# A change to a kernel

A Trainium2 kernel in raw Bass. Each change is traced through the code before it is run; then its result is given, and at the end why.

## The inputs

From the reference program:

~~~python
D_MODEL = 1024
BATCH = 1
SEQ = 512
DEPTH = 2
CHUNK = 64
SB_HEADS = 4
SB_HEAD_DIM = 64
SB_BLOCK = 128
GDN_HEADS = 4
GDN_HEAD_DIM = 128
GDN_CONV = 4
SC_WIDTH = 256
SC_CONV = 3
D_FF = 2816
PLE_DIM = 256
LN_EPS = 1e-5
NORM_EPS = 1e-6
ALPHA = (2 * DEPTH) ** 0.25
BETA = (8 * DEPTH) ** -0.25
SB_WIDTH = SB_HEADS * SB_HEAD_DIM
GDN_WIDTH = GDN_HEADS * GDN_HEAD_DIM
MIX_WIDTH = SB_WIDTH + GDN_WIDTH + SC_WIDTH
OFF_SB = 3 * SB_WIDTH
OFF_GDN_QKV = OFF_SB + 3 * GDN_WIDTH
OFF_GDN_Z = OFF_GDN_QKV + GDN_WIDTH
OFF_GDN_A = OFF_GDN_Z + GDN_HEADS
OFF_GDN_B = OFF_GDN_A + GDN_HEADS
IN_COLS = OFF_GDN_B + 3 * SC_WIDTH
HEAD_DIM = 128
N_MEM_TOK = 256
MEM_HEADS = 4
MEM_W = MEM_HEADS * HEAD_DIM
A_GROUPS = ((128, 1), (512, 4), (2048, 16))
N_A_GROUPS = len(A_GROUPS)
A_HEADS = 8
A_W = A_HEADS * HEAD_DIM
B_Q_HEADS = 8
B_KV_HEADS = 2
B_GROUP = B_Q_HEADS // B_KV_HEADS
B_W = B_Q_HEADS * HEAD_DIM
B_KV_W = B_KV_HEADS * HEAD_DIM
MIX_W = A_W
BRANCH_W = MIX_W + MEM_W
def setup_inputs(seed=0):
    out = dict(first_inputs(seed))
    for name, value in second_inputs(seed + 1).items():
        if name != "x":
            out[name + "_2"] = value
    return out
def setup_inputs(seed=0):
    import zlib
    import numpy as np
    out = dict(_drawn_inputs(seed))
    spreads = {}
    factors = {'gdn_norm_w': 8.0,
     'ple_b_gate': 8.0,
     'norm_g_2': 8.0,
     'mem_norm_g_2': 8.0,
     'mem_qn_g_2': 8.0,
     'mem_kn_g_2': 8.0,
     'qn_a_2': 8.0,
     'kn_a_2': 8.0,
     'qn_b_2': 8.0,
     'kn_b_2': 8.0}
    for name, (base, spread) in spreads.items():
        noise = np.random.default_rng([zlib.crc32(name.encode()), seed]).standard_normal(out[name].shape)
        drawn = base * np.exp(spread * noise) if base else spread * noise
        out[name] = __import__('jax').numpy.asarray(drawn.astype(out[name].dtype))
    for name, factor in factors.items():
        out[name] = (out[name] * factor).astype(out[name].dtype)
    return out
~~~

## The kernel

This version passes the check below. Parts that the changes do not touch are left out, as marked.

~~~python
from collections import namedtuple
from contextlib import ExitStack, contextmanager
import numpy as np
import concourse.bass as bass
from concourse import mybir
P = 128
S = 512
D = 1024
DC = D // P
DEPTH = 2
FF = 2816
FFC = FF // P
# ... lines 13 to 74 left out
    at, u = {}, 0
# ... lines 76 to 85 left out
BASE = unit_bases()
def build(nc, T):
    g = Chip()
    with ExitStack() as ctx:
        at = [(nc.sbuf_base + 31) // 32 * 32]
# ... lines 91 to 97 left out
        g.raw, _ = place("raw", (P, RING, UNIT), F32)
        g.wh, _ = place("w_hi", (P, RING, UNIT), F32R)
        g.wl, _ = place("w_lo", (P, RING, UNIT), F32R)
        g.Y, _ = place("Y", (P, DC, S), F32)
        g.XH, _ = place("x_hi", (P, DC, S), F32R)
        g.XL, _ = place("x_lo", (P, DC, S), F32R)
        g.T, squares = place("T", (P, 7, S), F32)
        g.SQ, _ = place("square_parts", (P, 2, S), F32R, squares)
        g.vec, _ = place("vec", (P, N_VEC), F32)
        g.mat, _ = place("mat", (P, N_MAT, P), F32)
        g.small, _ = place("small", (P, 16, 16), F32)
        g.ones, _ = place("ones_r", (P, P), F32R)
        g.suffix, _ = place("suffix_r", (P, P), F32R)
        arena = at[0]
        g.HH, _ = place("h_hi", (P, FFC, S), F32R)
        g.HL, _ = place("h_lo", (P, FFC, S), F32R)
        assert at[0] <= nc.sbuf_usable_end, (at[0], nc.sbuf_usable_end)
        end = at[0]
        def over(name, shape, dt, kib):
            t, off = place(name, shape, dt, arena + kib * 1024)
            assert off + int(np.prod(shape[1:])) * (2 if dt == BF16 else 4) <= end, name
            return t
        g.CV = over("conv_qkv", (P, 12, S), F32, 0)
        g.PR = over("proj_rest", (P, 16, S), F32, 24)
        g.AB = over("ab", (P, S), F32, 56)
        g.VT = over("sb_v_tok", (P, 4, 256), F32, 58)
        g.ZS = over("sb_z", (P, 2, 1280), F32, 62)
        g.SP = over("sb_softplus", (P, 2, 1280), F32, 72)
        g.SPL = over("sb_softplus_lo", (P, 2, 1280), F32R, 72)
        g.SPH = over("sb_softplus_hi", (P, 1280), F32R, 82)
        g.M = over("delta_m", (P, 4, S), F32, 32)
        g.E = over("delta_e", (P, 4, S), F32, 40)
        g.DD = over("delta_d", (P, 4, 2 * P), F32, 52)
        g.XS = over("delta_x", (P, 2, 2, P), F32, 56)
        g.EA = over("delta_ea", (P, 2, 2 * P), F32, 58)
        g.C = over("delta_c", (P, 2, S), F32, 60)
        g.QKM = over("delta_qk", (P, 4, S), F32, 64)
        g.KD = over("delta_k", (P, 4, S), F32, 72)
        g.EG = over("delta_eg", (P, 4, S), F32, 80)
        g.ST = over("delta_state", (P, 2, S), F32, 32)
        g.SD = over("delta_decayed", (P, S), F32, 60)
        g.VN = over("delta_vnew", (P, S), F32, 36)
        g.TM = over("delta_tmp", (P, S), F32, 38)
        g.PT_ = over("ple_p", (P, 2, S), F32, 0)
        g.PH = over("ple_hi", (P, 2, S), F32R, 4)
        g.PL = over("ple_lo", (P, 2, S), F32R, 8)
        g.PP = over("ple_proj", (P, 2, S), F32, 12)
        g.VV = over("v_tok", (P, 3, 4, S), F32, 0)
        g.QR = over("qk", (P, 2, 6, S), F32, 24)
        g.O = over("o", (P, 12, S), F32, 48)
        g.MASK = over("masks", (P, NT, 768), BF16, 72)
        g.ROPE = over("rope", (P, 2, S), F32, 78)
        g.RS = over("rstd", (P, 2, S), F32, 82)
        g.TR = over("rope_partner", (P, S), F32, 86)
        g.OH = over("o_hi", (P, 12, S), F32R, 0)
        g.OL = over("o_lo", (P, 12, S), F32R, 24)
        g.MEM = over("mem", (P, DC, N_MEM), F32, 60)
        g.NH = tuple(over(f"norm_hi{i}", (P, DC, N_MEM), F32R, k) for i, k in enumerate((68, 24)))
        g.NL = tuple(over(f"norm_lo{i}", (P, DC, N_MEM), F32R, k) for i, k in enumerate((76, 32)))
        g.MH = over("mem_hi", (P, DC, N_MEM), F32R, 56)
        g.ML = over("mem_lo", (P, DC, N_MEM), F32R, 64)
        g.MK = over("mem_k", (P, 4, N_MEM), F32, 48)
        g.MV = over("mem_v", (P, 2, S), F32, 52)
        g.MQ = over("mem_q", (P, 4, S), F32, 56)
        g.G = over("gate", (P, 12, S), F32, 24)
        g.OHM = over("mem_o_hi", (P, 4, S), F32R, 72)
        g.BV = over("b_v", (P, 4, 256), F32, 0)
        g.BK = over("b_k", (P, 2, S), F32, 4)
        g.BQ = over("b_q", (P, 8, S), F32, 8)
        g.ps = ctx.enter_context(nc.psum_tensor("ps", [P, 8, S], F32))
# ... lines 168 to 174 stand in the diff
            ab_t gates_in gates_out g_done gcol_mm gcol_done ug_done gb_mm eg_done kd_in so_done egc_done
            xzero_done ea_done dec_in dec_out kk_mm m_done kt_done kd_done vt_done vb_done c_done xmat_done xcopy_done ymat_done turn_done dcopy_done
            e_done qdec_done ks_done r_done vn_mm vn_done o_mm ogate_done ds_mm s_done osq_done oss_mm osr_done
            value_mm rope_read memhi_done memlo_done qraw_done qsq_done sqhi_done sqlo_done ones_done qss_mm qrs_done qk_done vcopy_done
            s_mm smax_done p_done pn_done pt_mm ptc_done o_mm2 o_done gate_done silu_g_done gout_done ohi_done olo_done proj_copied
            sort_in sort_out rms_done""".split()
        g.s = namedtuple("Semaphores", names)(*(ctx.enter_context(nc.semaphore(n)) for n in names))
        g.x_landed = [ctx.enter_context(nc.semaphore(f"x_landed{j}")) for j in range(DC)]
        g.raw_landed = [ctx.enter_context(nc.semaphore(f"raw_landed{i}")) for i in range(RING)]
        block = ctx.enter_context(nc.Block())
        block.sync(lambda sp: sync_program(nc, sp, g, T))
        block.gpsimd(lambda pool: pool_program(nc, pool, g, T))
        block.scalar(lambda act: act_program(nc, act, g, T))
        block.vector(lambda dve: dve_program(nc, dve, g, T))
        block.tensor(lambda pe: pe_program(nc, pe, g, T))
Unit = namedtuple("Unit", "kind u t r mid")
Sum = namedtuple("Sum", "r width")
Pair = namedtuple("Pair", "r")
Group = namedtuple("Group", "e0 n k")
R_MEM, E_MEM, ARENA_LANDED = (0, 56), (0, 48), (2, 3)
R_A, E_A, R_B, E_B = 8, 16, 64, 64
V_MEM, V_A, V_B = (0, 26), 2, 28
N_TILES_ATT = (48, 96)
LAST_GROUPS = (Group(E_MEM[1], 48, 49), Group(E_MEM[1], 48, 50))
OUT_ORDER = (tuple(range(12)), (8, 9, 10, 11, 0, 1, 2, 3, 4, 5, 6, 7))
AHEAD, AHEAD_GATE = 4, 4
OUT_BANKS = (0, 1, 2, 3, 6, 7, 4, 5)
def ahead_of(op):
    return op.t - AHEAD_GATE if isinstance(op, Unit) and op.kind == "gate" and op.t >= AHEAD_GATE else None
def out_hi(g, i, t):
    return g.OHM[:, t, :] if i and t < AHEAD else g.OH[:, t, :]
def silu_count(i, t):
    return 12 * i + t + 1 - (AHEAD if i else 0)
def memory_rest(i, groups):
    u0, r0 = BASE["AB"][i], R_MEM[i]
    ops = [Pair(r0)] + [Unit("mem_k", u0 + 4 + t, t, r0 + t, None) for t in range(2, 4)] + [Pair(r0 + 2)]
    for t in range(4):
        mid = groups.pop(0) if t >= 2 and groups else None
        ops.append(Unit("mem_q", u0 + 8 + t, t, r0 + 4 + t, mid))
        if t >= 1 and groups:
            ops.append(groups.pop(0))
        ops.append(Sum(r0 + 4 + t, S))
    return ops
def plan_a():
    groups = [Group(0, 16, k) for k in range(18)]
    ops = memory_rest(0, [])
    u = BASE["A"] + U_MEM
    for half in range(2):
        for t in range(12):
            mid = None
            if half and t in (1, 2, 3) and groups:
                mid = groups.pop(0)
            ops.append(Unit("a_v", u, 12 * half + t, None, mid))
            u += 1
            if groups:
                ops.append(groups.pop(0))
        for hd in range(4):
            for t in range(6):
                r = R_A + 24 * half + 6 * hd + t
                ops.append(Unit("a_qk", u, t, r, None))
                u += 1
                if groups and (hd == 0 or t in (1, 2, 4, 5)):
                    ops.append(groups.pop(0))
                ops.append(Sum(r, S))
            if hd == 0:
                groups = [Group(E_A + 16 * half, 16, k) for k in range(18)]
    for t in range(12):
        ops.append(Unit("gate", u, t, None, None))
# ... lines 243 to 246 left out
def plan_b():
    groups = [Group(E_MEM[1], 48, k) for k in range(51)]
    ops = memory_rest(1, groups)
    u = BASE["B"] + U_MEM
# ... lines 251 to 282 left out
    at = 1024 + S * (e % 3)
# ... lines 284 to 291 left out
    return g.RS[:, r % 2, 0:width] if width == N_MEM else g.ps[:, 2, :]
FAST = (R_MEM[0] + 7, R_A + 23, R_B + 1)
def parts(r):
    return r + 1 - sum(f <= r for f in FAST)
def square_cols(r, width):
    return slice(r % 2 * N_MEM, r % 2 * N_MEM + N_MEM) if width == N_MEM else slice(0, width)
def normed(g, r):
    if r in range(R_MEM[0], R_MEM[0] + 8) or r in range(R_MEM[1], R_MEM[1] + 8):
        t = r % 8
        return g.MK[:, t, :] if t < 4 else g.MQ[:, t - 4, :]
    if r < R_MEM[1]:
        return g.QR[:, (r - R_A) // 6 % 2, (r - R_A) % 6, :]
    return g.BK[:, r - R_B, :] if r < R_B + 2 else g.BQ[:, r - R_B - 2, :]
V_SB, V_CONV, V_SC, V_Z = 1, 7, 19, 25
SB_START, SB_STEP = 5, 4
V_VT, V_GATES, V_SBO = 7, 8, 24
V_QKN, V_DECAY, V_TURN = 20, 23, 25
OUT_BANK = (5, 6, 7, 3)
def qk_tiles(v):
    return range(3 * (v - V_QKN), min(3 * (v - V_QKN) + 3, 8)) if V_QKN <= v < V_DECAY else ()
def mix_bank(v):
    return v % 4 if v < SB_START else 3 + (v - SB_START) % 3
def sb_head(v, lag):
    h, rest = divmod(v - SB_START - lag, SB_STEP)
    return h if rest == 0 and 0 <= h < HEADS else None
def sb_out(g, t):
    return g.T[:, (6, 0)[t], :]
SB_OFF = (0, 512, 1024, 896)
SB_LEN = (512, 384, 256, 128)
def mixer_norm(l):
    return 4 * l + 1
def blocks(x, lev, side):
    return x.rearrange("p (q two b) -> p q two b", two=2, b=2 ** lev)[:, :, side, :]
def packed(x, lev):
    return x.rearrange("p (q b) -> p q b", b=2 ** lev)
SUMS = DC - 1
HALF = S // 2
HALVES = (slice(0, HALF), slice(HALF, S))
LAST = DC - 1
def late(n):
    return (6, 7) if n % 2 else (7,)
def early(n):
    return DC - len(late(n))
EARLY_AT = [sum(early(m) for m in range(n)) for n in range(9)]
LATE_AT = [sum(2 * len(late(m)) for m in range(n)) for n in range(9)]
SUM_AT = [sum(8 if m % 2 else 7 for m in range(n)) for n in range(9)]
SQ_AT = [sum(10 if m % 2 else 9 for m in range(n)) for n in range(9)]
Y_TAIL = EARLY_AT[8]
def y_early(n, j):
    return EARLY_AT[n] + j + 1
def y_late(n, half, j):
    return LATE_AT[n] + half * len(late(n)) + late(n).index(j) + 1
def summed(n, j, half=0):
    return SUM_AT[n] + j + 1 + (half if j in late(n) else 0)
def squared(n, j, half=0):
    return SQ_AT[n] + j + 1 + (half * len(late(n)) if j in late(n) else 0)
def stat(n, half, which):
    return 4 * n + 2 * half + which + 1
def by_half(n, half, j):
    return 16 * n + 8 * half + j + 1
def x_split(q, half, j):
    return j + 1 if q == 0 else 8 + 16 * (q - 1) + 8 * half + j + 1
LATE_BANK = {0: {(7, 0): 7, (7, 1): 3}, 1: {(6, 0): 7, (7, 0): 4, (6, 1): 3, (7, 1): 5},
             3: {(6, 0): 2, (7, 0): 3, (6, 1): 4, (7, 1): 5}}
STAT_BANK = {0: (4, 7), 1: (6, 3), 3: (6, 4)}
SLOT_BANK = {0: (5, 6), 1: (4, 7), 3: (7, 3)}
def norm_kind(n):
    return n % 4 if n % 2 else 0
# ... lines 360 to 365 stand in the diff
X_PARTS = (HALVES, (slice(0, S),))
X_EARLY = (0, 4)
SQUARE_SLOTS = ((2, 3, 4, 0, 1), (2, 3, 4))
VALUE_BANK = ((1, 5), (6, 7))
def rms_bank(g, i, part):
    if i == 0:
        return g.ps[:, 2, HALVES[part]], norm_bank(g, 7, part)[1], (norm_slot(g, 7, 0), norm_slot(g, 7, 1))
    return g.ps[:, 2, :], g.ps[:, 3, :], (g.ps[:, 4, :], g.ps[:, 5, :])
def key_out(g, i, t):
    return g.ps[:, 0, t * N_MEM:(t + 1) * N_MEM] if i == 0 else g.ps[:, t, 0:N_MEM]
def rms_square(g, i, part, j):
    return g.T[:, SQUARE_SLOTS[i][j % len(SQUARE_SLOTS[i])], X_PARTS[i][part]]
def rsq(i, part, j):
    return 16 * i + 8 * part + j + 1
def rsum(i, part, j):
    return 16 * i + 8 * part + j + 1 if i == 0 else 16 + j - 2
def gate_unit(u0, j):
    return u0 + j + (0, 0, 0, 1, 1, 2, 2, 2)[j]
PROJ_UNIT = (3, 6)
def sync_program(nc, sp, g, T):
    s = g.s
    w = T["weights"]
    def load(k, u, wait):
        src = w[u, :, :]
        if wait is not None:
            sp.wait_ge(s.lo_ready, wait)
        sp.dma_start(g.raw[:, k, :], src).then_inc(g.raw_landed[k], 16)
    for u in range(RING):
        load(u, u, None)
        for j in range(4 * u, 4 * u + 4) if u < 2 else ():
            sp.dma_start(g.Y[:, j, :], T["x_t"][:, j, :]).then_inc(g.x_landed[j], 16)
    sp.dma_start(g.vec[:, :], T["vecs"]).then_inc(s.const_landed, 16)
    sp.dma_start(g.mat[:, :, :], T["mats"]).then_inc(s.const_landed, 16)
    sp.dma_start(g.MEM[:, :, :], T["mem_t"]).then_inc(s.mem_landed, 16)
    with sp.Fori(1, N_UNITS // RING) as i:
        for k in range(RING):
            src = w[bass.ds(sp.snap(i * RING + k), 1), :, :].rearrange("a p n -> p (a n)")
            sp.wait_ge(s.lo_ready, i * RING + (k - RING + 1))
            sp.dma_start(g.raw[:, k, :], src).then_inc(g.raw_landed[k], 16)
    for u in range(N_UNITS // RING * RING, N_UNITS):
        load(u % RING, u, u - RING + 1)
    for n, j in enumerate(OUT_BANKS):
        sp.wait_ge(s.y_done, Y_TAIL + 8 + n + 1)
        sp.dma_start(T["out"][:, j, :], g.Y[:, j, :]).then_inc(s.out_landed, 16)
    sp.wait_ge(s.out_landed, 16 * DC)
def pool_program(nc, pool, g, T):
    s = g.s
    def low(k, ready):
        pool.wait_ge(s.hi_ready, ready)
        for part in (slice(0, UNIT // 2), slice(UNIT // 2, UNIT)):
            ins = pool.tensor_tensor(g.wl[:, k, part], g.raw[:, k, part], g.wh[:, k, part], ALU.subtract)
        ins.then_inc(s.lo_ready, 1)
    def low_many(u0, u1):
        u = u0
        while u < u1:
            loops = (u1 - u) // RING if u % RING == 0 else 0
            if loops > 1:
                with pool.Fori(u // RING, u // RING + loops) as i:
                    for k in range(RING):
                        low(k, i * RING + (k + 1))
                u += loops * RING
# ... lines 427 to 438 stand in the diff
            pool.wait_ge(s.eg_done, 4 * m + n + 1)
            pool.wait_ge(s.kk_mm, 4 * m + n + 1)
# ... lines 441 to 446 stand in the diff
            at = BASE["AB"][i] + (8, 6)[i]
            square_low(R_MEM[i] + r, N_MEM)
        for op in PLANS[i]:
            if isinstance(op, Unit) and op.r is not None and op.r not in FAST:
                low_many(at, op.u + 4)
                at = op.u + 4
                square_low(op.r, N_MEM if op.kind == "mem_k" else S)
    low_many(at, N_UNITS)
def act_program(nc, act, g, T):
    s, ps, flat = g.s, g.ps, g.flat
    link = Link(act, s.act_link)
    fn = nc.scalar.activation
    eps_ffn, eps_ln, eps_rms, one = (g.small[:, 15, k:k + 1] for k in range(4))
    def vec(name, k, n=1):
        return g.vec[:, VEC[name][0] + k:VEC[name][0] + k + n]
    def log_exp_tables():
        act.preload_act_table_set("natural_log_exp_and_others")
    def hi(u0, i=0):
        k = u0 % RING
        if u0 >= N_UNITS:
            return
        act.wait_ge(g.raw_landed[k], i * 16 + 16 * (u0 // RING + 1))
        if u0 >= RING:
            act.wait_ge(s.unit_done, i * RING + (u0 - RING + 1))
        fn(g.wh[:, k, :], g.raw[:, k, :], ACT.Copy).then_inc(s.hi_ready, 1)
    def hi_many(u0, n):
        loops = n // RING
        if loops > 1:
            with act.Fori(0, loops) as i:
                for k in range(RING):
                    hi(u0 + RING + k, i)
        else:
            loops = 0
        for k in range(loops * RING, n):
            hi(u0 + RING + k)
    def square(n, j, half=None):
        cols = slice(0, S) if half is None else HALVES[half]
        if j >= 2:
            act.wait_ge(s.sqsum_done, summed(n, j - 2))
        if half is None:
            act.wait_ge(s.y_done, y_early(n, j))
        else:
            act.wait_ge(s.ylate_done, y_late(n, half, j))
        fn(g.T[:, 2 + j % 2, cols], g.Y[:, j, cols], ACT.Square).then_inc(s.sq_done, 1)
    def inv_sqrt(out, src, scale, eps, sem):
        link(fn(out, src, ACT.Ln, scale=scale, bias=eps))
        fn(out, out, ACT.Exp, scale=-0.5).then_inc(sem, 1)
    def mean_square(n, half):
        act.wait_ge(s.stat_done, stat(n, half, 1))
        total, _ = norm_bank(g, n, half)
        fn(g.T[:, 0, HALVES[half]], total, ACT.Square, scale=1.0 / D).then_inc(s.mean_sq, 1)
    def deviation(n, half, eps):
        act.wait_ge(s.var_done, 2 * n + half + 1)
# ... lines 500 to 506 stand in the diff
        log = g.T[:, 5, X_PARTS[i][part]]
        act.wait_ge(s.rsum_done, rsum(i, part, DC - 1))
        link(fn(log, total, ACT.Ln, scale=1.0 / D, bias=eps_rms))
        fn(rstd, log, ACT.Exp, scale=-0.5).then_inc(s.std_done, 1)
    def norm(n, eps, units, gates=None, middle=None):
        if n == 0:
            act.wait_ge(s.const_landed, 32)
            fn(g.ones[:, :], g.mat[:, M_ONES, :], ACT.Copy).then_inc(s.ones_done, 1)
            fn(g.suffix[:, :], g.mat[:, M_SUFFIX, :], ACT.Copy).then_inc(s.ones_done, 1)
        units = list(units)
        def next_unit():
            if units:
                hi(units.pop(0))
        def late_part(half):
            for j in late(n):
                if gates is not None:
                    gates(j, half)
                if half == 0 and j == late(n)[0] and n % 4 == 3:
                    square(n, 5)
            for j in late(n):
                square(n, j, half)
        late_part(0)
        mean_square(n, 0)
        next_unit()
        deviation(n, 0, eps)
        for half in range(2):
            cols = HALVES[half]
            for j in range(DC):
                z, shift = norm_slot(g, n, j), vec("ln_b", 8 * n + j)
                act.wait_ge(s.norm_done, by_half(n, half, j))
                if n == 7:
                    if j >= 5:
                        act.wait_ge(s.rsum_done, rsum(0, half, j - 5))
                    fn(rms_square(g, 0, half, j), z, ACT.Square, bias=shift).then_inc(s.rsq_done, 1)
                else:
                    fn(g.XH[:, j, cols], z, ACT.Identity, bias=shift).then_inc(s.xhi_done, 1)
                fn(g.Y[:, j, cols], z, ACT.Identity, bias=shift).then_inc(s.x_done, 1)
                if n == 7 and half:
                    if j == 2:
                        x_rstd(0, 0)
                    if j == 3:
                        next_unit()
                if half == 0:
                    if j == 1:
                        next_unit()
                    if j == 3:
                        late_part(1)
                        next_unit()
                    if j == 5:
                        mean_square(n, 1)
                    if j == 6:
                        deviation(n, 1, eps)
                    if j == 7:
                        if n < 7:
                            next_unit()
                        if middle is not None:
                            middle()
        assert not units
    def x_square(j):
        act.wait_ge(s.y_done, Y_TAIL + j + 1)
        if 3 <= j < X_EARLY[1] + 3:
            act.wait_ge(s.xsum_done, j - 2)
        elif j >= 3:
            act.wait_ge(s.rsum_done, rsum(1, 0, j - 3))
        fn(rms_square(g, 1, 0, j), g.Y[:, j, :], ACT.Square).then_inc(s.rsq_done, 1)
    def ffn(c, n):
        u0, v0 = BASE[f"in{c}"], BASE[f"out{c}"]
# ... lines 574 to 600 left out
        if c == 3:
            for j in range(DC):
                act.wait_ge(s.sort_in, j + 1)
                fn(g.Y[:, j, :], g.T[:, 4 + j % 2, :], ACT.Copy).then_inc(s.sort_out, 1)
# ... lines 605 to 626 left out
    def mixer(m):
        u0 = BASE[f"mix{m}"]
# ... lines 629 to 751 left out
        n, v0 = mixer_norm(m), BASE[f"mixout{m}"]
# ... lines 753 to 756 left out
    def ple(l):
        n, u0 = 4 * l + 3, BASE[f"ple{l}"]
# ... lines 759 to 778 left out
        def gate(j, half):
            cols, out = HALVES[half], g.T[:, 4 + j % 2, HALVES[half]]
# ... lines 781 to 829 left out
    def group(op):
# ... lines 831 to 841 left out
        if k < n:
            e = e0 + k
            kind, _, _ = att_kind(e)
# ... lines 845 to 852 left out
    def memory_squares():
        for j in range(DC):
            if j >= 2:
                act.wait_ge(s.mem_sum, j - 1)
            fn(g.T[:, 1 + j % 2, 0:N_MEM], g.MEM[:, j, :], ACT.Square).then_inc(s.mem_sq, 1)
    def memory_rstd():
        log_exp_tables()
        act.wait_ge(s.mem_stat, 1)
        inv_sqrt(g.T[:, 3, 0:N_MEM], ps[:, 4, 0:N_MEM], 1.0 / D, eps_rms, s.mem_std)
    def memory_split(i):
        for j in range(DC):
            act.wait_ge(s.mem_rms, 8 * i + j + 1)
# ... lines 865 to 874 left out
    def memory(i):
        u0 = BASE["AB"][i]
        def split(part, after):
            _, _, slots = rms_bank(g, i, part)
            for j in range(DC):
                act.wait_ge(s.rms_done, rsq(i, part, j))
                fn(g.XH[:, j, X_PARTS[i][part]], slots[j % 2], ACT.Copy).then_inc(s.xhi_done, 1)
# ... lines 882 to 923 left out
    def ahead(h):
        if h < AHEAD:
# ... lines 926 to 931 left out
            fn(out, out, ACT.Exp, scale=-1.0).then_inc(s.osig_done, 1)
# ... lines 933 to 943 left out
        after = None
# ... lines 945 to 966 left out
    def tail(i):
        u0 = BASE["AB"][i] + (U_A, U_B)[i] - 12
# ... lines 969 to 986 left out
    for j in range(DC):
        act.wait_ge(g.x_landed[j], 16)
        fn(g.XH[:, j, :], g.Y[:, j, :], ACT.Copy).then_inc(s.xhi_done, 1)
        if j == 4:
            hi(1)
    for k in range(2, RING):
        hi(k)
    act.wait_ge(s.consts_done, 3)
    for l in range(DEPTH):
        ffn(2 * l, 4 * l)
        mixer(l)
        ffn(2 * l + 1, 4 * l + 2)
        ple(l)
    for i in range(2):
        memory(i)
        attend(i)
        tail(i)
def dve_program(nc, dve, g, T):
    s, ps, flat = g.s, g.ps, g.flat
    link = Link(dve, s.dve_link)
    v = nc.vector
    ones, ident, upper = g.mat[:, M_ONES, :], g.mat[:, M_IDENT, :], g.mat[:, M_UPPER, :]
    def vec(name, k, n=1):
        return g.vec[:, VEC[name][0] + k:VEC[name][0] + k + n]
    def heads(x):
        return x.rearrange("p (h q) -> p h q", h=4)
    def over_heads(x):
        return x.unsqueeze(1).broadcast_to([P, 4, P])
    def over_cols(k, n):
        return g.small[:, k, 4 * n:4 * n + 4].unsqueeze(2).broadcast_to([P, 4, P])
    def small4(k):
        return g.small[:, k, :].rearrange("p (n h) -> p n h", h=4)
    def add_up(acc, sq, j, sem, count):
        if j == 0:
            v.tensor_copy(acc, sq).then_inc(sem, 1)
        else:
            v.tensor_tensor(acc, acc, sq, ALU.add).then_inc(sem, 1)
        dve.wait_ge(sem, count)
    def sum_y(n, j, half=None):
        cols = slice(0, S) if half is None else HALVES[half]
        if half is None:
            dve.wait_ge(s.y_done, y_early(n, j))
        else:
            dve.wait_ge(s.ylate_done, y_late(n, half, j))
        add_up(g.T[:, 0, cols], g.Y[:, j, cols], j, s.ysum_done, summed(n, j, half or 0))
    def sum_sq(n, j, half=None):
        cols = slice(0, S) if half is None else HALVES[half]
        dve.wait_ge(s.sq_done, squared(n, j, half or 0))
        add_up(g.T[:, 1, cols], g.T[:, 2 + j % 2, cols], j, s.sqsum_done, summed(n, j, half or 0))
    def x_sum(j):
        dve.wait_ge(s.rsq_done, rsq(1, 0, j))
        add_up(g.T[:, 1, :], rms_square(g, 1, 0, j), j, s.xsum_done, j + 1)
    def norm(n, write, middle=None):
        def late_part(half):
            for j in late(n):
                write(j, half)
            for j in late(n)[:-1]:
                sum_y(n, j, half)
            if half == 0:
                sum_sq(n, early(n) - 1)
            for j in late(n)[:-1]:
                sum_sq(n, j, half)
        def variance(half):
            _, squares = norm_bank(g, n, half)
            var = g.T[:, 6, HALVES[half]]
            dve.wait_ge(s.mean_sq, 2 * n + half + 1)
            link(v.scalar_tensor_tensor(out=var, in0=squares, scalar=1.0 / D, in1=g.T[:, 0, HALVES[half]],
                                        op0=ALU.mult, op1=ALU.subtract))
# ... lines 1055 to 1062 stand in the diff
                    .then_inc(s.centre_done, 1)
        def scaled(half, j):
            _, rstd = norm_bank(g, n, half)
            dve.wait_ge(s.centre_done, by_half(n, half, j))
            if half or j >= 2:
                dve.wait_ge(s.x_done, by_half(n, half, j - 2))
                if n < 7:
                    dve.wait_ge(s.xlo_done, x_split(n + 1, half, j - 2))
            v.scalar_tensor_tensor(out=norm_slot(g, n, j), in0=g.Y[:, j, HALVES[half]], scalar=vec("ln_g", 8 * n + j),
                                   in1=rstd, op0=ALU.mult, op1=ALU.mult).then_inc(s.norm_done, 1)
        def low(half, j):
            if n < 7:
                cols = HALVES[half]
                dve.wait_ge(s.xhi_done, x_split(n + 1, half, j))
                dve.wait_ge(s.x_done, by_half(n, half, j))
                v.scalar_tensor_tensor(out=g.XL[:, j, cols], in0=norm_slot(g, n, j), scalar=vec("ln_b", 8 * n + j),
                                       in1=g.XH[:, j, cols], op0=ALU.add, op1=ALU.subtract).then_inc(s.xlo_done, 1)
        late_part(0)
        variance(0)
        for half in range(2):
            dve.wait_ge(s.std_done, 2 * n + half + 1)
            for j in range(DC):
                scaled(half, j)
                if j >= 1:
                    low(half, j - 1)
                centre(half, j + 2)
                if half == 0 and j == 3:
                    late_part(1)
                if half == 0 and j == 6:
                    variance(1)
                if half and j == 3 and middle is not None:
                    middle()
            low(half, DC - 1)
    def ffn(c, n):
        u0, v0 = BASE[f"in{c}"], BASE[f"out{c}"]
        def pair(i):
            for k in range(2):
                j = bass.ds(i * 2 + k, 1)
                dve.wait_ge(s.silu_done, i * 2 + (FFC * c + k + 1))
                dve.wait_ge(s.unit_done, i * 4 + (u0 + 2 * k + 2))
                if c == 3:
                    v.tensor_tensor(rows_of(g.T[:, 6, :]), rows_of(g.T[:, 4 + k, :]), classes(ps[:, 2 + k, :]),
                                    ALU.mult).then_inc(s.gated_done, 1)
                else:
                    v.tensor_tensor(g.T[:, 6, :], g.T[:, 4 + k, :], ps[:, 2 + k, :], ALU.mult)\
                        .then_inc(s.gated_done, 1)
                dve.wait_ge(s.gated_done, i * 2 + (FFC * c + k + 2))
                v.tensor_copy(g.HH[:, j, :].rearrange("p a n -> p (a n)"), g.T[:, 6, :]).then_inc(s.hhi_done, 1)
                dve.wait_ge(s.hhi_done, i * 2 + (FFC * c + k + 1))
                v.tensor_tensor(g.HL[:, j, :].rearrange("p a n -> p (a n)"), g.T[:, 6, :],
                                g.HH[:, j, :].rearrange("p a n -> p (a n)"), ALU.subtract).then_inc(s.hlo_done, 1)
                dve.wait_ge(s.hlo_done, i * 2 + (FFC * c + k + 1))
        done = 0
        if c == 0:
            done = 6
            pair(0)
            memory_sums()
            pair(1)
            pair(2)
            memory_norm(0)
            pair(3)
            memory_norm(1)
            pair(4)
            pair(5)
            dve.wait_ge(s.mem_stored, 64)
        with dve.Fori(done, FFC // 2) as i:
            pair(i)
        if c == 3:
            for j in range(DC):
                if j >= 2:
                    dve.wait_ge(s.sort_out, j - 1)
                v.tensor_copy(rows_of(g.T[:, 4 + j % 2, :]), classes(g.Y[:, j, :])).then_inc(s.sort_in, 1)
            dve.wait_ge(s.sort_out, DC)
        def write(j, half=None):
            cols = slice(0, S) if half is None else HALVES[half]
            src, ready = (ps[:, j, :], s.y_done) if half is None else \
                (ps[:, LATE_BANK[0][j, half], 0:HALF], s.ylate_done)
            v.scalar_tensor_tensor(out=g.Y[:, j, cols], in0=g.Y[:, j, cols], scalar=2 * ALPHA, in1=src,
                                   op0=ALU.mult, op1=ALU.add).then_inc(ready, 1)
# ... lines 1142 to 1160 left out
    def mixer(m):
        u0 = BASE[f"mix{m}"]
        def convolve(t, src):
# ... lines 1164 to 1166 left out
            for d in (1, 2, 3):
                ins = v.scalar_tensor_tensor(out=g.CV[:, t, d:S], in0=src[:, 0:S - d], scalar=tap(d),
                                             in1=g.CV[:, t, d:S], op0=ALU.mult, op1=ALU.add)
# ... lines 1170 to 1172 left out
        def short_conv(k, src):
# ... lines 1174 to 1184 left out
            for d in (1, 2):
                link(v.scalar_tensor_tensor(out=h[:, d:S], in0=c[:, 0:S - d], scalar=tap(d), in1=h[:, d:S],
                                            op0=ALU.mult, op1=ALU.add))
# ... lines 1188 to 1244 left out
        for w in range(29):
# ... lines 1246 to 1266 left out
            if w == SB_START:
                dve.wait_ge(s.ab_t, m + 1)
                ab = ps[:, 7, 0:32].rearrange("p (n c) -> p n c", c=8)
                v.tensor_tensor(small4(0), ab[:, :, 0:4],
                                vec("dt_bias", 4 * m, 4).unsqueeze(1).broadcast_to([P, 4, 4]), ALU.add)
                v.tensor_copy(small4(1), ab[:, :, 4:8]).then_inc(s.gates_in, 1)
            h = sb_head(w, 0)
            if h is not None:
# ... lines 1275 to 1279 left out
                for c in range(NT):
                    blk = zs[:, SB_OFF[c]:SB_OFF[c] + P]
                    ins = v.tensor_tensor(blk, blk, g.mat[:, M_DIAG, :], ALU.add)
                ins.then_inc(s.zs_done, 1)
            h = sb_head(w, 1)
            if h is not None:
# ... lines 1286 to 1288 left out
                v.scalar_tensor_tensor(out=sp, in0=g.ZS[:, h % 2, :], scalar=0.0, in1=sp, op0=ALU.max, op1=ALU.add)\
# ... lines 1290 to 1295 left out
            if w == V_GATES + 1:
                dve.wait_ge(s.gates_out, m + 1)
                ga, sp, gg, beta = (g.small[:, k, :] for k in (0, 2, 3, 4))
                link(v.scalar_tensor_tensor(out=sp, in0=ga, scalar=0.0, in1=sp, op0=ALU.max, op1=ALU.add))
# ... lines 1300 to 1302 left out
                link(v.tensor_scalar(beta, beta, 1.0, None, ALU.add))
# ... lines 1304 to 1355 left out
        for n in range(NT):
# ... lines 1357 to 1370 left out
            elif n < NT - 1:
# ... lines 1372 to 1376 left out
                v.tensor_tensor(g.ST[:, (n + 1) % 2, :], g.SD[:, :], ps[:, 3, :], ALU.add).then_inc(s.s_done, 1)
# ... lines 1378 to 1383 left out
        n, v0 = mixer_norm(m), BASE[f"mixout{m}"]
        def write(j, half=None):
            cols = slice(0, S) if half is None else HALVES[half]
            src, ready = (ps[:, OUT_BANK[j % 4], :], s.y_done) if half is None else \
                (ps[:, LATE_BANK[1][j, half], 0:HALF], s.ylate_done)
            v.scalar_tensor_tensor(out=g.Y[:, j, cols], in0=g.Y[:, j, cols], scalar=ALPHA, in1=src,
                                   op0=ALU.mult, op1=ALU.add).then_inc(ready, 1)
# ... lines 1391 to 1403 left out
    def ple(l):
# ... lines 1405 to 1408 left out
        def write(j, half=None):
            cols = slice(0, S) if half is None else HALVES[half]
            proj = ps[:, 4 + j % 4, cols] if half is None else g.PP[:, j - 6, cols]
            link(v.tensor_tensor(g.T[:, 6, cols], g.T[:, 4 + j % 2, cols], proj, ALU.mult))
            v.scalar_tensor_tensor(out=g.Y[:, j, cols], in0=g.Y[:, j, cols], scalar=ALPHA, in1=g.T[:, 6, cols],
                                   op0=ALU.mult, op1=ALU.add).then_inc(s.y_done if half is None else s.ylate_done, 1)
# ... lines 1415 to 1436 left out
    def memory_sums():
        for j in range(SUMS):
            dve.wait_ge(s.mem_sq, j + 1)
            add_up(g.T[:, 0, 0:N_MEM], g.T[:, 1 + j % 2, 0:N_MEM], j, s.mem_sum, j + 1)
    def memory_norm(i):
        dve.wait_ge(s.mem_std, 1)
# ... lines 1443 to 1446 left out
        for j in range(DC):
            if 8 * i + j >= 2:
                dve.wait_ge(s.memlo_done, 8 * i + j - 1)
            v.scalar_tensor_tensor(out=g.T[:, 1 + j % 2, 0:N_MEM], in0=g.MEM[:, j, :], scalar=vec("mem_g", 8 * i + j),
                                   in1=g.T[:, 3, 0:N_MEM], op0=ALU.mult, op1=ALU.mult).then_inc(s.mem_rms, 1)
# ... lines 1452 to 1464 left out
    def qk_rope(r, u):
# ... lines 1466 to 1484 left out
        v.tensor_tensor(x[0:n, :], x[0:n, :], partner, ALU.add).then_inc(s.qraw_done, 1)
# ... lines 1486 to 1518 left out
    def group(op):
# ... lines 1520 to 1524 left out
        if k < n:
            kind, _, c = att_kind(e)
# ... lines 1527 to 1530 left out
            if kind == "a":
                dve.wait_ge(s.pt_mm, e - 1)
                v.tensor_tensor_reduce(buf, flat[:, 4 * S:4 * S + width], g.MASK[:, c, :], -1.0, -2 * MASKED, ALU.add,
# ... lines 1534 to 1536 left out
        if k >= 2:
            kind, _, _ = att_kind(e - 2)
# ... lines 1539 to 1544 left out
    def memory_raw(i):
        dve.wait_ge(s.unit_done, BASE["AB"][i] + 2)
        for t in range(2):
            v.tensor_copy(g.MK[:, t, :], key_out(g, i, t)).then_inc(s.qraw_done, 1)
    def x_norm(i, part):
        cols = X_PARTS[i][part]
        _, rstd, slots = rms_bank(g, i, part)
        def low(j):
            dve.wait_ge(s.xhi_done, X_SPLIT + rsq(i, part, j))
            v.tensor_tensor(g.XL[:, j, cols], slots[j % 2], g.XH[:, j, cols], ALU.subtract).then_inc(s.xlo_done, 1)
        dve.wait_ge(s.std_done, 16 + 2 * i + part + 1)
        if i == 0:
            dve.wait_ge(s.x_done, by_half(7, 1, DC - 1))
        for j in range(DC):
            if j >= 2 or part:
                dve.wait_ge(s.xlo_done, X_SPLIT + rsq(i, part, j - 2))
            v.scalar_tensor_tensor(out=slots[j % 2], in0=g.Y[:, j, cols], scalar=vec("norm_g", 8 * i + j), in1=rstd,
# ... lines 1562 to 1565 left out
    def memory_values(i):
        dve.wait_ge(s.unit_done, BASE["AB"][i] + 6)
        for t in range(2):
            v.tensor_copy(g.MV[:, t, :], ps[:, VALUE_BANK[i][t], :]).then_inc(s.vcopy_done, 1)
    def memory(i):
        if i == 0:
            x_norm(0, 0)
            x_norm(0, 1)
            for t in range(2, 4):
                qk_raw(t, BASE["AB"][0] + 7, g.MK[:, t, :], 0, N_MEM, (t % 2) * N_MEM)
# ... lines 1576 to 1594 left out
    def ahead(h):
# ... lines 1596 to 1600 left out
        if 1 <= h <= AHEAD:
            o = g.O[:, OUT_ORDER[1][h - 1], :]
            dve.wait_ge(s.osig_done, h)
# ... lines 1604 to 1625 left out
        after = None
# ... lines 1627 to 1657 left out
    def tail(i):
        u0 = BASE["AB"][i] + (U_A, U_B)[i] - 12
# ... lines 1660 to 1664 left out
        for half in range(2):
# ... lines 1666 to 1670 left out
            for n in range(4):
# ... lines 1672 to 1676 left out
                v.tensor_tensor(g.Y[:, j, :], g.Y[:, j, :], ps[:, j, :], ALU.add).then_inc(s.y_done, 1)
# ... lines 1678 to 1681 left out
    for j in range(DC):
        dve.wait_ge(s.xhi_done, j + 1)
        v.tensor_tensor(g.XL[:, j, :], g.Y[:, j, :], g.XH[:, j, :], ALU.subtract).then_inc(s.xlo_done, 1)
# ... lines 1685 to 1699 left out
def pe_program(nc, pe, g, T):
# ... lines 1701 to 1723 left out
    def split_tiles(q, u0, outs):
        def part(half, tiles, last):
            cols = HALVES[half]
            for kc in range(DC):
                pe.wait_ge(s.xhi_done, x_split(q, half, kc))
# ... lines 1729 to 1733 left out
                pe.wait_ge(s.xlo_done, x_split(q, half, kc))
                for t in tiles:
                    wh, _ = weight(u0 + t)
# ... lines 1737 to 1746 left out
    def first_tiles(q, u0, outs):
# ... lines 1748 to 1750 left out
        for t, out in enumerate(outs):
            wh, wl = weight(u0 + t)
            pe.wait_ge(s.hi_ready, u0 + t + 1)
            for kc in range(DC):
                c = slice(kc * P, (kc + 1) * P)
                pe.wait_ge(s.xhi_done, kc + 1)
                mm(out, wh[:, c], g.XH[:, kc, :], start=kc == 0, stop=False)
                pe.wait_ge(s.xlo_done, kc + 1)
# ... lines 1759 to 1765 left out
        for half in range(halves):
# ... lines 1767 to 1796 left out
    def half_tile(out, u, half, ready):
        wh, wl = weight(u)
        cols = HALVES[half]
# ... lines 1800 to 1807 left out
    def out_tiles(u0, n):
# ... lines 1809 to 1822 left out
        for q in range(3 * FFC, 4 * FFC):
            ins = block(q, ps[:, LATE_BANK[0][7, 0], 0:HALF], HALVES[0])
        ins.then_inc(s.late_mm, 1)
        pe.wait_ge(s.y_done, y_early(n, 3))
        for q in range(3 * FFC, 4 * FFC):
            ins = block(q, ps[:, LATE_BANK[0][7, 1], 0:HALF], HALVES[1])
# ... lines 1829 to 1832 left out
    def stats(n, half):
        cols = HALVES[half]
        total, squares = norm_bank(g, n, half)
# ... lines 1836 to 1838 left out
        mm(total, ones, g.T[:, 0, cols], start=True, stop=False)
# ... lines 1840 to 1842 left out
        mm(total, ones, g.Y[:, LAST, cols], start=False, stop=True).then_inc(s.stat_done, 1)
# ... lines 1844 to 1846 left out
    def rms_stats(i, part, first, end):
        out, _, _ = rms_bank(g, i, part)
        if X_EARLY[i] and first == X_EARLY[i]:
            pe.wait_ge(s.xsum_done, X_EARLY[i])
            mm(out, ones, g.T[:, 1, :], start=True, stop=False).then_inc(s.rsum_done, 1)
        for j in range(first, end):
            pe.wait_ge(s.rsq_done, rsq(i, part, j))
            mm(out, ones, rms_square(g, i, part, j), start=j == 0, stop=j == DC - 1).then_inc(s.rsum_done, 1)
    def memory_stats():
        out = ps[:, 4, 0:N_MEM]
        pe.wait_ge(s.const_landed, 32)
        pe.wait_ge(s.mem_sum, SUMS)
        mm(out, ones, g.T[:, 0, 0:N_MEM], start=True, stop=False)
        pe.wait_ge(s.mem_sq, 8)
        mm(out, ones, g.T[:, 1 + SUMS % 2, 0:N_MEM], start=False, stop=True).then_inc(s.mem_stat, 1)
    def ffn(c, n):
        u0, v0 = BASE[f"in{c}"], BASE[f"out{c}"]
# ... lines 1864 to 1909 left out
    def mixer(m):
        u0 = BASE[f"mix{m}"]
# ... lines 1912 to 2029 left out
        v0 = BASE[f"mixout{m}"]
# ... lines 2031 to 2100 left out
    def ple(l):
        n, u0 = 4 * l + 3, BASE[f"ple{l}"]
# ... lines 2103 to 2200 left out
    def group(op):
# ... lines 2202 to 2217 left out
        if k >= 2:
            e = e0 + k - 2
            kind, hd, _ = att_kind(e)
# ... lines 2221 to 2233 left out
        if k < n:
            e = e0 + k
            kind, hd, _ = att_kind(e)
# ... lines 2237 to 2246 left out
    def memory(i):
        u0 = BASE["AB"][i]
# ... lines 2249 to 2253 left out
        if i == 0:
# ... lines 2255 to 2260 left out
            pe.wait_ge(s.std_done, 17)
# ... lines 2262 to 2267 left out
            pe.wait_ge(s.std_done, 18)
        else:
# ... lines 2270 to 2275 left out
            pe.wait_ge(s.std_done, 19)
# ... lines 2277 to 2299 left out
    def attend(i):
        for op in PLANS[i]:
            if isinstance(op, Unit) and op.kind == "mem_q" and op.t == 0:
                pe.wait_ge(s.xlo_done, X_SPLIT + 8 * (i + 2))
# ... lines 2304 to 2332 left out
    def tail(i):
        u0 = BASE["AB"][i] + (U_A, U_B)[i] - 12
        for half in range(2):
# ... lines 2336 to 2385 left out
def weight_stream(x):
    parts = []
    for l in range(DEPTH):
        for half in range(2):
            w = x["ffn_w_in"][l, half]
            w = w.reshape(D, 2, FFC, P).transpose(0, 2, 1, 3).reshape(D, 2 * FF)
            out = x["ffn_w_out"][l, half]
            by_tile = out[:, D // 2:].reshape(FFC, P, 4, P).transpose(2, 0, 1, 3).reshape(-1, DC, P, P)
            ffn = [weight_tiles(w), weight_out(out)[:FFC // 2],
                   by_tile.transpose(0, 2, 1, 3).reshape(FFC // 2, P, UNIT)]
            if half == 0:
                parts += ffn
                w = x["mix_w_in"][l]
                ab = np.zeros((D, P), w.dtype)
                ab[:, 0:8] = w[:, 2816:2824]
                gate, c, h = (w[:, 2824 + 256 * k:3080 + 256 * k].reshape(D, 2, P) for k in range(3))
# ... lines 2402 to 2416 left out
    for half in range(2):
# ... lines 2418 to 2428 left out
    parts += [weight_tiles(w[:, 1024:1280]), weight_moving(w[:, 1280:1536], 256), weight_tiles(w[:, 0:1024]),
              weight_tiles(w[:, 2048:])[list(OUT_ORDER[1])],
              weight_out(x["w_out_2"][1].reshape(12, P, D)[list(OUT_ORDER[1])].reshape(12 * P, D))]
# ... lines 2432 to 2481 left out
def kernel(**inputs):
# ... lines 2483 to 2500 left out
    T = {k: nc.dram_tensor("in_" + k, a.shape, mybir.dt.from_np(a.dtype), kind="ExternalInput").ap()
         for k, a in arrays.items()}
# ... lines 2503 to 2506 left out
    out = np.empty((S, D), np.float32)
    out[CLASS_ORDER] = r.results[0]["out_t"].transpose(2, 1, 0).reshape(S, D)
    return out.reshape(1, S, D)
~~~

## The check

Each version is built for the chip and then run in the instruction-level simulator with its race detector on. The run must end, and the outputs must be finite and agree with the reference within bounds. A version can fail by a data race, a semaphore race, a deadlock, NaN or inf, wrong values, a read of memory that it has not written, or a refusal by the build. The simulator fills memory that was never written with NaN and refuses most reads of bytes that still belong to an earlier tile. The race detector takes semaphore waits and drains, with what follows from them, as order. Queue order serves between TensorE's matmuls and transposes, except in the row-tile case below; on another engine it does not order a compute instruction's write after an earlier compute instruction's read, whatever the distance. It also counts as data races, when nothing orders them, two engines on one PSUM bank and 32-partition quadrant, reads included; two matmuls from different row tiles of one tiling mode into one bank and quadrant; and two Pool instructions in which different Q7 cores both read or both write the same 16 partitions, the cores being counted from each operand's start partition. A wait on an engine's compute instruction covers its earlier compute instructions. Most reads of SBUF or PSUM bytes last written under another tensor's name are refused, padding included.

## Change 1, to the kernel above

~~~diff
--- before.py
+++ after.py
@@ -168,7 +168,7 @@
         g.flat = g.ps[:, :, :].rearrange("p b n -> p (b n)")
         names = """out_done const_landed arena_landed ple_landed mem_landed mem_stored hi_ready lo_ready unit_done consts_done
             silu_done gated_done hhi_done hlo_done y_done ylate_done late_mm ysum_done sq_done sqsum_done stat_done
-            var_done std_done centre_done norm_done x_done xhi_done xlo_done mean_sq osig_done rsq_done rsum_done xsum_done mem_sq mem_sum mem_stat mem_std mem_rms dve_link act_link out_landed
+            var_done std_done mean_out centre_done norm_done x_done xhi_done xlo_done mean_sq osig_done rsq_done rsum_done xsum_done mem_sq mem_sum mem_stat mem_std mem_rms dve_link act_link out_landed
             ph_done pl_done sig_done proj_evac cvs_done z_done
             sbvt_done sbv_copied z_mm zs_done ln_done sp_done sphi_done splo_done suf_done arg_done att_done sbo_done
             mixsrc_done mixhi_done mixlo_done qksq_done ss_done ssr_done qkn_done
@@ -360,6 +360,8 @@
 def norm_bank(g, n, half):
     b = STAT_BANK[norm_kind(n)][half]
     return g.ps[:, b, 0:HALF], g.ps[:, b, HALF:S]
+def norm_unit(n):
+    return BASE[("mix0", "in1", "ple0", "in2", "mix1", "in3", "ple1")[n]] + 1 + n % 2
 def norm_slot(g, n, j):
     return g.ps[:, SLOT_BANK[norm_kind(n)][j % 2], 0:HALF]
 X_SPLIT = 8 + 16 * 7
@@ -427,12 +429,25 @@
             else:
                 low(u % RING, u + 1)
                 u += 1
+    def centre(n, half):
+        pool.wait_ge(s.mean_out, 2 * n + half + 1)
+        for j in range(1, DC):
+            y = g.Y[:, j, HALVES[half]]
+            pool.tensor_tensor(y, y, g.T[:, 0, HALVES[half]], ALU.add).then_inc(s.centre_done, 1)
+    def norm_low(at, n):
+        u = norm_unit(n)
+        low_many(at, u)
+        centre(n, 0)
+        low_many(u, u + 2)
+        centre(n, 1)
+        return u + 2
     def square_low(r, width):
         cols = square_cols(r, width)
         pool.wait_ge(s.sqhi_done, parts(r))
         pool.tensor_tensor(g.SQ[:, 0, cols], g.T[:, 0, cols], g.SQ[:, 1, cols], ALU.subtract).then_inc(s.sqlo_done, 1)
     at = 0
     for m in range(DEPTH):
+        at = norm_low(at, 4 * m)
         for n in range(NT):
             low_many(at, BASE[f"mix{m}"] + V_DECAY + 1 + n + RING + 1)
             at = BASE[f"mix{m}"] + V_DECAY + 1 + n + RING + 1
@@ -441,6 +456,8 @@
             q = g.CV[:, 0:4, n * P:(n + 1) * P]
             pool.tensor_tensor(q, q, g.EG[:, n, :].rearrange("p (h q) -> p h q", h=4), ALU.mult)\
                 .then_inc(s.qdec_done, 1)
+        for n in range(4 * m + 1, min(4 * m + 4, 7)):
+            at = norm_low(at, n)
     for i in range(2):
         for r in range(2):
             low_many(at, BASE["AB"][i] + (8, 6)[i])
@@ -500,7 +517,10 @@
         _, rstd = norm_bank(g, n, half)
         log = g.T[:, 5, HALVES[half]]
         link(fn(log, g.T[:, 6, HALVES[half]], ACT.Ln, bias=eps))
-        act.wait_ge(s.centre_done, by_half(n, half, 1))
+        if n < 7:
+            act.wait_ge(s.mean_out, 2 * n + half + 1)
+        else:
+            act.wait_ge(s.centre_done, by_half(n, half, 1))
         fn(rstd, log, ACT.Exp, scale=-0.5).then_inc(s.std_done, 1)
     def x_rstd(i, part):
         total, rstd, _ = rms_bank(g, i, part)
@@ -1055,8 +1075,11 @@
             v.tensor_scalar(var, var, 0.0, None, ALU.max).then_inc(s.var_done, 1)
             for j in range(2):
                 centre(half, j)
+            if n < 7:
+                total, _ = norm_bank(g, n, half)
+                v.tensor_scalar(g.T[:, 0, HALVES[half]], total, -1.0 / D, None, ALU.mult).then_inc(s.mean_out, 1)
         def centre(half, j):
-            if j < DC:
+            if j < (1 if n < 7 else DC):
                 total, _ = norm_bank(g, n, half)
                 y = g.Y[:, j, HALVES[half]]
                 v.scalar_tensor_tensor(out=y, in0=total, scalar=-1.0 / D, in1=y, op0=ALU.mult, op1=ALU.add)\
~~~

### Trace

1. The diff, in order.
   - Semaphore list: adds `mean_out`.
   - `norm_unit(n)`: a new unit index, `BASE[...] + 1 + n % 2`, for n = 0..6.
   - Pool: new `centre(n, half)` waits on `mean_out`, then adds `g.T[:, 0, HALVES[half]]` into `g.Y[:, j, ...]` for j = 1..7, each with `.then_inc(s.centre_done, 1)`. New `norm_low` places it between `low_many` calls.
   - Pool main loop: `norm_low(at, 4 * m)` before the delta loop, and n = 4m+1 up to min(4m+4, 7)-1 after it.
   - ACT `deviation`: for n < 7 it waits on `mean_out` instead of `centre_done`.
   - DVE `variance`: for n < 7 it writes -total/D into `g.T[:, 0, HALVES[half]]` and increments `mean_out`.
   - DVE `centre`: for n < 7 only j = 0 remains.

2. Coverage of n. For m = 0, Pool runs n = 0, then 1, 2, 3. For m = 1, it runs n = 4, then range(5, 7), so 5 and 6. Norm 7 stays on DVE with j up to 7. Seven norms times two halves gives 14 `mean_out` increments, and the waits ask for 2n+half+1, from 1 to 14. The counts agree.

3. Operand legality. Pool reads `g.Y` and `g.T`, both SBUF fp32, and writes `g.Y`. The Trainium skill (PSUM) says GpSimd cannot touch PSUM; the negated mean is copied from PSUM `total` to SBUF by DVE, so Pool never reads the bank. This closes.

4. Does the new write to T[0] hit a live value? ACT's `mean_square` writes T[0] in the half. The DVE `scalar_tensor_tensor` that makes `var` reads it and is wrapped in `link(...)`, as a dependent step is, before the `tensor_scalar(var, ...)`. PE's read of T[0] in `stats` precedes `stat_done`, which ACT waits for before `mean_square`. The overwrite comes after these. `late_part(1)` works in the other 256 columns. Pool's reads follow `mean_out`, which DVE increments on the write itself. The bytes are written before the first read.

5. PSUM bank of `total` and `rstd`. ACT writes `rstd` into columns HALF..S of the bank whose columns 0..HALF hold `total`. DVE's last read of `total` in that half is now the `mean_out` write itself. ACT waits `mean_out >= 2n+half+1`, which also covers the earlier `centre(half, 0)` read. No two engines meet in the bank, so this suspicion closes.

6. Does Pool write Y while older readers run? Pool's add follows `mean_out`, after `mean_sq`, after `stat_done(n, half, 1)`. PE's read of `g.Y[:, LAST, cols]` carries that very increment or the one before it, which the wait also covers. The squares and sums of the half lie upstream of the statistics. Columns of the other half are disjoint.

7. The count of `centre_done`. Targets come from `by_half(n, half, j)` = 16n + 8·half + j + 1. With n = 0, half 0: DVE increments for j = 0 (value 1), then issues `mean_out`. Pool starts after `mean_out` is 1, and a wait covers the engine's earlier instructions, so Pool's j = 1..7 give 2..8. `scaled(0, 0)` waits 1 and `scaled(0, 1)` waits 2: each is met by one definite increment. Middle trip: `scaled(0, 3)` waits 4, which is Pool's j = 3.

8. The crossing of halves. Is DVE's half-1 increment ordered after Pool's half-0 j = 7? In DVE's loop, at j = 6:
   - `scaled(0, 6)` waits `centre_done >= 7`, which proves Pool's j = 6 only.
   - `low(0, 5)` follows; `centre(0, 8)` does nothing.
   - `if half == 0 and j == 6: variance(1)` runs. It waits `mean_sq >= 2`, then writes `var`, then runs `centre(1, 0)`, which increments `centre_done`.
   - At j = 7, `scaled(0, 7)` waits `centre_done >= 8`.

   Pool's j = 7 add is the increment meant for 8. DVE's `centre(1, 0)` is also an increment of the same semaphore, issued before the wait for 8. If it lands first, the value goes 7 to 8 with Pool's j = 7 still unfinished.

9. Does another wait supply the missing order? `mean_sq >= 2` comes from ACT's `mean_square(n, 1)`, placed at ACT's half-0 j = 5, after `norm_done` for j = 5, so it proves Pool's j = 5. It also waits `stat_done(0, 1, 1)`, fed by PE `stats(n, 1)`, which reads T[0] and Y in half-1 columns; those do not depend on Y[7] in half 0. `scaled(0, 6)` also waits `x_done` and `xlo_done` for j = 4. `link` is DVE's own semaphore. `mean_out` runs from DVE to Pool and orders nothing back. None of these covers Pool's j = 7, as far as the printed lines show.

10. In the version before the change all sixteen increments came from DVE in one stream: `centre(0, 7)` was issued at j = 5, before `variance(1)` at j = 6. The split between engines removes that. As far as the printed lines show, two engines now have unordered increments around the wait for 16n+8, in every one of norms 0 to 6.

11. The result if the wrong increment serves: `scaled(0, 7)` reads `g.Y[:, 7, 0:256]` while Pool writes it. That is a data race as a consequence, but it exists only because the wait at 8 can be met by either increment, so the semaphore fault is the root.

12. The remaining wraps. In half 1, Pool waits `mean_out >= 2n+2`, which follows `centre(1, 0)`, and its own j = 7 of half 0 is earlier on Pool; values 10..16 are then definite. `scaled(1, 7)` waits 16n+16, so the next norm's DVE increment is ordered. For n = 7, DVE starts after norm 6's 112. Only the half boundary is open.

13. Deadlock. `low_many(u, u + 2)` between the halves needs `hi_ready` up to u+2. ACT calls `next_unit()` after `mean_square(n, 0)`, at j = 1 and at j = 3. The unit lists passed to `norm` are left out, so no cycle can be shown from the printed lines, and those calls do not wait for half 1's centring.

14. Weighing. Operands, bank and T[0] hold. The wait `by_half(n, 0, 7)` can be satisfied by DVE's `centre(1, 0)` or by Pool's j = 7 add, with nothing in the printed lines ordering the two, first at norm 0. The forecast is that the race detector reports a semaphore race on `centre_done`; a data race on Y[7] is the nearest alternative.

Verdict before the run: it fails with a semaphore race (chance of passing: 5 in 100).

### Result

The version failed with a semaphore race.

~~~text
SemaphoreRace: DVE (I-6940) waits for semaphore $124 centre_done >= 24, which can be met by Pool (I-355) (incremented it to 24) and also by DVE (I-6936) (incremented it to 25): on hardware the wait may pass after either.
~~~

## Trying a fix

Steps 8 and 14 found this fault. The message shows it at norm 1: 24 is by_half(1, 0, 7), I-355 is Pool's add for j = 7, and I-6936 is DVE's centre(1, 0), issued before the wait I-6940.

~~~diff
--- before.py
+++ after.py
@@ -1074,4 +1074,6 @@
                                         op0=ALU.mult, op1=ALU.subtract))
             v.tensor_scalar(var, var, 0.0, None, ALU.max).then_inc(s.var_done, 1)
+            if half and n < 7:
+                dve.wait_ge(s.centre_done, by_half(n, 0, DC - 1))
             for j in range(2):
                 centre(half, j)
~~~

DVE now adds nothing for half 1 until 16n + 8 is reached, and only Pool's j = 7 add can supply that count. The later wait in scaled(0, 7) is then safe too, since centre(1, 0) follows everything it counted. Pool issues its seven half-0 adds with no wait between them, so the new wait adds no cycle. What remains is a fault in left-out lines that this race hid, likely a deadlock over weight units. Chance of passing: 82 in 100.

The patched version passed the check.

The run confirms that the added wait orders the half-1 increments in norms 0 to 6; the patched version was not run on a chip. The patch cures the fault. It gives up an overlap: DVE's `centre(1, 0)` and the second `mean_out` write can no longer run beside Pool's last half-0 add, the one for j = 7. The deadlock named as a remaining risk was a guess at left-out lines and did not appear. No other place to mend shows.

## Why change 1 failed

The deciding rule is in the message: the wait "may pass after either". The code supplies the two incrementers. A count says how many increments have landed, not whose.

A chip could be harmed: `scaled(0, 7)` could read `g.Y[:, 7, 0:256]` before or during centring. Not run. The Trainium skill's big-picture page says that engines run in parallel and synchronise only through semaphores. Before the change, all these increments came from DVE's own stream.

The trace in hindsight. Step 8 decided it, with the right mechanism and the right pair of engines. Step 14's "first at norm 0" does not fit the message, whose 24 is 16·1 + 8·0 + 7 + 1, so the reported case is norm 1. Step 10's "in every one of norms 0 to 6" is borne out by the message for norm 1 alone; why norm 0 was not reported is not shown. Step 9's "None of these covers Pool's j = 7" was worked for norm 0 and is unproved there too: it did not follow the `hi` calls that ACT makes through `next_unit()` before `mean_square(n, 1)`, whose wait on `raw_landed` leads back through `lo_ready` to Pool. Step 9 also described `stats`, several of whose lines are left out. Step 6's "carries that very increment" rests on the same lines: `stat` counts two increments per half and the awaited one is the second, while the print does not show which of the two the read of `g.Y[:, LAST, cols]` carries. Step 13 also rested on left-out lines; the patched version ran to its end, so no deadlock is there. The data race of step 11 was not reported. In the patched version its overlap is closed, because `variance(1)` waits for Pool's j = 7 before DVE's next increment.

To carry over. When part of a loop's work moves to another engine but both engines keep incrementing one counting semaphore, check at each wait, especially where the next half's first increment is issued early, whether an increment that the wait was not meant to count could supply the awaited value. It cannot if it is ordered after the wait, or after the increments that the wait counts.
